# A change to a kernel

A Trainium2 kernel in raw Bass. Each change is traced through the code before it is run; then its result is given, and at the end why.

## The inputs

From the reference program:

~~~python
D_MODEL = 1024
BATCH = 1
SEQ = 512
DEPTH = 1
N_META = 16
BLOCK = 128
PAD = BLOCK - N_META
CHUNK = 64
HG_HEADS = D_MODEL // 128
HG_DK = 128
HG_DV = 128
HG_KDIM = HG_HEADS * HG_DK
HG_WIDTH = HG_HEADS * HG_DV
DA_HEADS = D_MODEL // 128
DA_D = 64
DA_WIDTH = DA_HEADS * 2 * DA_D
ROPE_DIM = DA_D // 4
ROPE_THETA = 500000.0
EPS = 1e-6
PROJ_SIZES = (HG_KDIM, HG_KDIM, HG_WIDTH, HG_WIDTH,
              DA_WIDTH, DA_WIDTH, DA_WIDTH, DA_WIDTH, D_MODEL, D_MODEL)
PROJ_WIDTH = sum(PROJ_SIZES)
kernel_name = "hgrn2_diffattn_gated_hybrid"
_drawn_inputs = setup_inputs
def setup_inputs(seed: int = 0) -> dict:
    key = jax.random.key(seed)
    ks = jax.random.split(key, 14)
    f32 = jnp.float32
    nrm = lambda k, shape, s: jax.random.normal(k, shape, f32) * s
    return {
        "x": nrm(ks[0], (BATCH, SEQ, D_MODEL), 1.0),
        "meta_tokens": nrm(ks[1], (N_META, D_MODEL), 1.0),
        "norm_g": 1.0 + nrm(ks[2], (DEPTH, D_MODEL), 0.02),
        "w_in": nrm(ks[3], (DEPTH, D_MODEL, PROJ_WIDTH), D_MODEL ** -0.5),
        "hg_lb_logits": nrm(ks[4], (DEPTH + 1, HG_KDIM), 0.5),
        "hg_norm_g": 1.0 + nrm(ks[5], (DEPTH, HG_DV), 0.02),
        "da_lambda": nrm(ks[6], (DEPTH, 4, DA_D), 0.1),
        "da_norm_g": 1.0 + nrm(ks[7], (DEPTH, 2 * DA_D), 0.02),
        "w_branch_a": nrm(ks[8], (DEPTH, HG_WIDTH, D_MODEL), HG_WIDTH ** -0.5),
        "w_branch_b": nrm(ks[9], (DEPTH, DA_WIDTH, D_MODEL), DA_WIDTH ** -0.5),
        "w_out": nrm(ks[10], (DEPTH, D_MODEL, D_MODEL), D_MODEL ** -0.5),
        "final_g": 1.0 + nrm(ks[11], (D_MODEL,), 0.02),
    }
def setup_inputs(seed=0):
    import zlib
    import numpy as np
    out = dict(_drawn_inputs(seed))
    spreads = {}
    factors = {'norm_g': 3.44, 'hg_norm_g': 8.0, 'da_norm_g': 8.0, 'final_g': 2.827}
    for name, (base, spread) in spreads.items():
        noise = np.random.default_rng([zlib.crc32(name.encode()), seed]).standard_normal(out[name].shape)
        drawn = base * np.exp(spread * noise) if base else spread * noise
        out[name] = __import__('jax').numpy.asarray(drawn.astype(out[name].dtype))
    for name, factor in factors.items():
        out[name] = (out[name] * factor).astype(out[name].dtype)
    return out
~~~

## The kernel

This version passes the check below. Parts that the changes do not touch are left out, as marked.

~~~python
import numpy as np
import concourse.bass as bass
from concourse import mybir
F32 = mybir.dt.float32
F32R = mybir.dt.float32r
BF16 = mybir.dt.bfloat16
U8 = mybir.dt.uint8
ALU = mybir.AluOpType
ACT = mybir.ActivationFunctionType
AX = mybir.AxisListType
P = 128
D = 1024
SEQ = 512
META = 16
TOK = META + SEQ
KT = D // P
HEADS = D // P
CH = SEQ // P
NT = CH + 1
EPS = 1e-6
LAM_INIT = 0.2
DA_D = 64
SCALE = DA_D ** -0.5
ROPE_DIM = DA_D // 4
ROPE_THETA = 500000.0
NEG = -1e30
HUGE = 3e38
LEVELS = [1 << i for i in range(7)]
X_ORDER = (0, 1, CH, 2, 3)
HQ, HF, HI, HZ, AQ, AK, AV, AZ, GA, GB = (i * D for i in range(10))
UNIT = 1024
BLK = 512
SLOTS = 8
RAW = 2
UNITS = 4
COLS = (HI, HZ, AV, AZ)
PAIRS = ((HF, HQ), (AK, AQ))
PARTS = 7
PER_HEAD = 2 * UNITS + 2 * PARTS
FIRST = 2 * UNITS
GATES = KT - 2
G0 = FIRST + PER_HEAD * HEADS
B0 = G0 + PARTS * GATES
ORDER = [(d, 0) for d in range(4)] + [(d, 1) for d in range(4)] + [(d, j) for d in range(4, KT) for j in range(2)]
BRANCH_UNITS = len(ORDER)
ALL_UNITS = BRANCH_UNITS + 8
Y_BANKS = ((3, 0, 1, 2), (4, 5, 6, 7))
OUT_BANKS = ((3, 4, 0, 5), (1, 6, 2, 7))
SLOTS_A_HEAD = 8 * UNITS + 4 * PARTS
HG_STEPS = ["l1", "l2", "l4", "l8", "l16", "l32", "l64", "keys", "values", "sums", "out", "turn"]
AT_STEPS = ["s0", "s1", "values", "t0", "s2", "a0", "t1", "a1", "t2", "s3", "a2", "t3", "a3", "turn"]
HG, AT = len(HG_STEPS), len(AT_STEPS)
HG_AT = dict(zip(HG_STEPS, (3, 8, 11, 14, 17, 20, 23, 26, 30, 33, 36, 42)))
AT_AT = dict(zip(AT_STEPS, (23, 23, 30, 33, 33, 36, 37, 40, 42, 44, 46, 50, 52, 58)))
# ... lines 55 to 76 left out
def build(nc, x, meta_tokens, norm_g, w_in, lb_logits, hg_norm_g, da_lambda, da_norm_g,
# ... lines 78 to 84 left out
    def at(name, shape, dt, offset):
        size = int(np.prod(shape[1:])) * {BF16: 2, U8: 1}.get(dt, 4)
        return nc.alloc_sbuf_tensor_at(name, shape, dt, offset=offset), offset + (size + 31) // 32 * 32
    base = 16512
    uT_hi, o = at("uT_hi", [P, KT, TOK], F32R, base)
    uT_lo, o = at("uT_lo", [P, KT, TOK], F32R, o)
    t_hi, o = at("t_hi", [P, 4, KT // 2, SEQ // 2], F32R, o)
    t_raw, _ = at("t_raw", [P, 4, KT // 2, SEQ // 2], F32, o)
# ... lines 93 to 134 left out
    kT_hi, o = at("kT_hi", [P, TOK], F32R, o)
    kT_lo, o = at("kT_lo", [P, TOK], F32R, o)
    qT_hi, o = at("qT_hi", [P, SEQ], F32R, o)
    qT_lo, o = at("qT_lo", [P, SEQ], F32R, o)
    region_e = o
    e1, o = at("e1", [P, 2, TOK], F32, o)
    e2, o = at("e2", [P, 2, TOK], F32, o)
    shuf = e2[:, 1, :]
    vT_a, o = at("vT_a", [P, TOK], F32, o)
    vT_b, o = at("vT_b", [P, TOK], F32, o)
    v_a, o = at("v_a", [P, NT, P], F32, o)
    assert o <= 229344
# ... lines 147 to 160 left out
    def cols(n):
        taken[0] += n
        return small[:, taken[0] - n:taken[0]]
# ... lines 164 to 169 left out
    ps = nc.alloc_psum_tensor("ps", [P, 8, 512], F32)
    def bank(i):
        return ps[:, i, :]
    B_HG, B_S, B_T, B_A = 3, 4, 6, 7
    PAIR = ps[:, 0:2, 0:TOK // 2]
    def level_bank(e):
        return B_S + 1 if e in (2, 4) else B_HG
# ... lines 177 to 185 left out
    p1_saved, comb, c11_taken, k_tanh, g_tanh = (sem(n) for n in ("p1_saved", "comb", "c11_taken", "k_tanh", "g_tanh"))
    t1_sum, t3_sum, t_hi_ready, t_ready = sem("t1_sum"), sem("t3_sum"), sem("t_hi_ready"), sem("t_ready")
    t2_sum, t4_sum = sem("t2_sum"), sem("t4_sum")
    oahi_ready, oalo_ready = sem("oahi_ready"), sem("oalo_ready")
    v_pre, a_pre, g_pre, pe_pre = sem("v_pre"), sem("a_pre"), sem("g_pre"), sem("pe_pre")
# ... lines 191 to 208 left out
    def made(h, i):
        return FIRST + PER_HEAD * h + i + 1
    def blk(a, i):
        i %= SLOTS
        return a[:, i // 2, i % 2 * BLK:(i % 2 + 1) * BLK]
    def raw_at(r):
        return w_raw[:, r, :] if r < RAW else w_raw2[:, r - RAW, :]
    def part_src(r, j):
        return (raw_at(r)[:, 0:BLK], raw_at(r)[:, 0:BLK], w_sum[:, :], raw_at(r + 1)[:, 0:BLK],
                raw_at(r)[:, BLK:], raw_at(r + 1)[:, BLK:], raw_at(r)[:, BLK:])[j]
    SUM_OF = {1: 3, 2: 1, 3: 2, 6: 4}
    def unit_hi(act, r, loads, slot, free):
        act.wait_ge(w_loaded[r], 16 * loads)
        if free is not None:
            act.wait_ge(w_used, free)
        act.activation(w_hi[:, slot, :], raw_at(r), ACT.Copy).then_inc(hi_ready, 1)
    def unit_lo(eng, n, r, slot, ready):
        eng.wait_ge(hi_ready, n)
        eng.tensor_tensor(w_lo[:, slot, :], raw_at(r), w_hi[:, slot, :].bitcast(F32), ALU.subtract).then_inc(ready, 1)
    def part_hi(act, q, j, r, loads, i, free):
        if j in SUM_OF:
            act.wait_ge(sums, 4 * q + SUM_OF[j])
        else:
            act.wait_ge(w_loaded[r + 1 if j == 5 else r], 16 * loads)
        act.wait_ge(w_used, free)
        act.activation(blk(w_hi, i), part_src(r, j), ACT.Copy).then_inc(pair_hi, 1)
    def part_lo(eng, q, j, r, i, ready):
        eng.wait_ge(pair_hi, PARTS * q + j + 1)
        eng.tensor_tensor(blk(w_lo, i), part_src(r, j), blk(w_hi, i).bitcast(F32), ALU.subtract).then_inc(ready, 1)
    def walk(t, at_e, *dims):
        return bass.AP(t.tensor, t.offset + at_e, [list(t.ap[0])] + [list(d) for d in dims])
    HALF = SEQ // 2
    def backwards(a, k):
        return walk(a[:, k, :], META + HALF + P - 1, (P, CH // 2), (-1, P))
    def first_half(t, m):
        return walk(t, 0, (HALF + m, 2), (2 * m, HALF // (2 * m)), (1, m))
    def second_half(t, m):
        return walk(t, m, (HALF - m, 2), (2 * m, HALF // (2 * m)), (1, m))
    def hg(h, step):
        return HG * (h + 1) + HG_STEPS.index(step) + 1
    def atn(h, step):
        return AT * (h + 1) + AT_STEPS.index(step) + 1
    def s_from(b):
        return n_keys(0) if b == 1 else 0
    def n_keys(b):
        return META + (b + 1) * P
    def gates_at(d):
        if d == 0:
            return kk[:, META:TOK], walk(q_1[:, 0, :], 0, (1, SEQ))
        if d == 1:
            return kT[:, META:TOK], qT[:, :]
        return tg[:, 2 * d - 4, :], tg[:, 2 * d - 3, :]
    block = nc.Block()
    with block:
        @block.sync
        def _(sp):
            def load(r, src):
                sp.dma_start(raw_at(r).rearrange("p (k n) -> p k n", k=src.shape[1]), src).then_inc(w_loaded[r], 16)
            def columns(h, col, r):
                load(r, w_in[:, :, bass.ds(h * P + col, P)])
            def units_of_head(h):
                sp.wait_ge(lo_ready, UNITS + h + 1)
                sp.sem_inc(slot_free, 1)
                columns(h, AV, 0)
                sp.wait_ge(av_lo, 3 * h + 1)
                sp.sem_inc(slot_free, 1)
                columns(h, AZ, 1)
            def pair_of_head(h, r, h_next, cols):
                if r == 0:
                    sp.wait_ge(av_lo, 3 * h + 2)
                else:
                    sp.wait_ge(pair_lo, PARTS * (2 * h + 1))
                sp.sem_inc(slot_free, 1)
                columns(h_next, cols[0], 0)
                if r == 0:
                    sp.wait_ge(av_lo, 3 * h + 3)
                    sp.sem_inc(slot_free, 1)
                columns(h_next, cols[1], 1)
# ... lines 287 to 348 left out
                        sp.dma_start(x_res[:, i, :], x[i * P:(i + 1) * P, :]).then_inc(xres_loaded, 16)
            for i in range(CH):
                for half, ready in enumerate((y_left, y_right)):
                    sp.wait_ge(ready, i + 1)
                    sp.dma_start(out[i * P:(i + 1) * P, 512 * half:512 * (half + 1)],
                                 y_out[:, i, 512 * half:512 * (half + 1)]).then_inc(stored, 16)
            sp.wait_ge(stored, 16 * 2 * CH)
        @block.gpsimd
        def _(pool):
            pool.memset(half_neg, -0.5).then_inc(g_pre, 1)
            for tail in (pT[:, CH, :], v_b[:, CH, :], v_a[:, CH, :], k_tok[:, CH - 1, :]):
                pool.memset(tail, 0.0).then_inc(g_pre, 1)
            pool.wait_ge(g_pre, 1)
            for n, i in enumerate(X_ORDER):
                m = P if i < CH else META
                pool.wait_ge(x_ms, n + 1)
                pool.tensor_tensor(rstd[0:m, i:i + 1], ms[0:m, i:i + 1], half_neg[0:m, 0:1], ALU.pow) \
                    .then_inc(x_rstd, 1)
            half_1, half_2 = slice(META, META + HALF), slice(META + HALF, TOK)
            k_1, k_2 = slice(0, KT // 2), slice(KT // 2, KT)
            pool.wait_ge(u_ready_lo, NT)
            t3 = t_raw[:, 2, :, :]
            pool.tensor_tensor(t3, uT_hi[:, k_2, half_2].bitcast(F32), uT_hi[:, k_1, half_2].bitcast(F32),
                               ALU.subtract).then_inc(t3_sum, 1)
            pool.wait_ge(t3_sum, 1)
            pool.tensor_tensor(t3, t3, uT_lo[:, k_2, half_2].bitcast(F32), ALU.add).then_inc(t3_sum, 1)
            pool.wait_ge(t3_sum, 2)
            pool.tensor_tensor(t3, t3, uT_lo[:, k_1, half_2].bitcast(F32), ALU.subtract).then_inc(t3_sum, 1)
            def t_low(i, n):
                pool.wait_ge(t_hi_ready, n)
                pool.tensor_tensor(t_lo[:, i, :, :], t_raw[:, i, :, :], t_hi[:, i, :, :].bitcast(F32),
                                   ALU.subtract).then_inc(t_ready, 1)
            pool.wait_ge(t2_sum, 2)
            t4 = t_raw[:, 3, :, :]
            pool.tensor_tensor(t4, uT_hi[:, k_2, half_1].bitcast(F32), t_raw[:, 1, :, :],
                               ALU.subtract).then_inc(t4_sum, 1)
            pool.wait_ge(t4_sum, 1)
            pool.tensor_tensor(t4, t4, uT_lo[:, k_2, half_1].bitcast(F32), ALU.add).then_inc(t4_sum, 1)
            t_low(0, 1)
            t_low(2, 2)
            t_low(1, 3)
            t_low(3, 4)
            def sum_1(r, loads):
                pool.wait_ge(w_loaded[r + 1], 16 * loads)
                pool.tensor_tensor(w_sum[:, :], raw_at(r + 1)[:, 0:BLK], raw_at(r + 1)[:, BLK:], ALU.add) \
                    .then_inc(sums, 1)
            def sum_3(r, loads):
                pool.wait_ge(w_loaded[r], 16 * loads)
                a_21 = raw_at(r + 1)[:, 0:BLK]
                pool.tensor_tensor(a_21, raw_at(r)[:, 0:BLK], a_21, ALU.subtract).then_inc(sums, 1)
            def sum_2(q, r):
                pool.wait_ge(sums, 4 * q + 1)
                a_11 = raw_at(r)[:, 0:BLK]
                pool.tensor_tensor(a_11, w_sum[:, :], a_11, ALU.subtract).then_inc(sums, 1)
            def sum_4(q, r):
                pool.wait_ge(sums, 4 * q + 3)
                a_12 = raw_at(r)[:, BLK:]
                pool.tensor_tensor(a_12, a_12, raw_at(r)[:, 0:BLK], ALU.subtract).then_inc(sums, 1)
            def rstd_pow(n):
                pool.wait_ge(ms_ready, n)
                pool.tensor_tensor(rstd[:, 0:CH], ms[:, 0:CH], half_neg[:, 0:CH], ALU.pow).then_inc(rstd_ready, 1)
            def head(h, last):
                def low(r, j):
                    part_lo(pool, 2 * h + r, j, 0, 2 * UNITS + PARTS * r + j, pair_lo)
# ... lines 413 to 454 left out
        def _(pe):
            def three(dst, w, rhs, start, stop):
                pe.matmul(dst, w[0], rhs[0], start=start, stop=False, skip_group_check=True)
                pe.matmul(dst, w[0], rhs[1], start=False, stop=False, skip_group_check=True)
                return pe.matmul(dst, w[1], rhs[0], start=False, stop=stop, skip_group_check=True)
# ... lines 460 to 474 left out
            def recurrent_out(s, b):
                if s == 1:
                    t = bank(2)[:, b * HALF:(b + 1) * HALF]
                else:
                    t = ps[:, b, b * META:META + HALF]
                return t.rearrange("p (c t) -> p c t", t=P) if b else t
            def recurrent_in(s, b, k):
                if b:
                    return tuple(backwards(a, k) for a in (uT_hi, uT_lo))
                return tuple(a[:, k, META if s == 1 else 0:META + HALF] for a in (uT_hi, uT_lo))
            def section(s, slot, ks):
                for k in ks:
# ... lines 487 to 491 left out
                    elif s % 2 == 0:
                        for b in range(2):
                            rhs = tuple(a[:, k, b * (TOK // 2):(b + 1) * (TOK // 2)] for a in (uT_hi, uT_lo))
                            last = three(PAIR[:, b, :], w, rhs, k == 0, k == KT - 1)
                    else:
                        rhs = tuple(a[:, k, META:TOK] for a in (uT_hi, uT_lo))
                        last = three(bank(2), w, rhs, k == 0, k == KT - 1)
                    if k % 4 == 3:
                        last.then_inc(w_used, 1)
            def unit(h, j, k):
                if k == 0:
                    if j == 0:
                        pe.wait_ge(lo_ready, UNITS + h + 1)
                        pe.wait_ge(c11_taken, 2 * h + 2)
                    else:
                        pe.wait_ge(av_lo, 3 * h + j)
                    if j < 2:
                        pe.wait_ge(comb, 10 * h + 9 + j)
                    else:
                        pe.wait_ge(sec_taken, UNITS * h + UNITS + j - 1)
                section(4 + j, j, [k])
            def part(q, j, half, i, lo_done, meta):
# ... lines 514 to 524 left out
                for k in (2 * half, 2 * half + 1):
                    if j in (0, 4):
                        dst = bank(0)[:, from_:META + HALF]
                        rhs = tuple(a[:, j + k, from_:META + HALF] for a in (uT_hi, uT_lo))
                    elif j == 6:
                        dst = bank(2)[:, 0:HALF]
                        rhs = tuple(a[:, KT // 2 + k, META + HALF:TOK] for a in (uT_hi, uT_lo))
                    else:
                        dst = bank(2 if j == 2 else 1)[:, 0:HALF]
# ... lines 534 to 553 left out
            def half_section(s, half):
                pe.wait_ge(lo_ready, s + 1)
                pe.wait_ge(u_ready_lo, (3, NT)[half])
                for k in range(KT):
                    last = three(recurrent_out(s, half), tuple(a[:, s + 3 & 3, k * P:(k + 1) * P] for a in (w_hi, w_lo)),
                                 recurrent_in(s, half, k), k == 0, k == KT - 1)
                    if half == 1 and k % 4 == 3:
                        last.then_inc(w_used, 1)
# ... lines 562 to 601 left out
            def keys_token_major(h):
                pe.wait_ge(lvl_ready, 7 * h + 7)
                pe.wait_ge(lvl_taken, 7 * h + 7)
                for c in range(CH - 1):
                    pe.transpose(bank(B_HG)[:, c * P:(c + 1) * P],
                                 kk[:, META + c * P:META + (c + 1) * P], ident[:, :])
                pe.transpose(bank(B_HG)[0:META, (CH - 1) * P:], kk[:, 0:META], ident[:, :]).then_inc(hg_done, 1)
            def values_token_major(vT, b, done):
                for c in range(CH):
                    mm = pe.transpose(bank(b)[:, c * P:(c + 1) * P],
                                      vT[:, META + c * P:META + (c + 1) * P], ident[:, :])
                mm.then_inc(done, 1)
            def state_sums(h):
                pe.wait_ge(va_ready, h + 1)
                g = bank(B_HG)
                for c in range(CH - 1):
                    pe.matmul(g[:, (c + 1) * P:(c + 2) * P], k_tok[:, c, :], v_a[:, c, :], start=True, stop=True)
                pe.matmul(g[:, 0:P], k_tok[:, CH - 1, :], v_a[:, CH, :], start=True, stop=True) \
                    .then_inc(hg_done, 1)
            def outputs(h):
                pe.wait_ge(st_ready, h + 1)
                for c in range(CH):
                    dst = bank(B_HG)[:, c * P:(c + 1) * P]
                    pe.matmul(dst, aa[:, c, :], v_a[:, c, :], start=True, stop=False)
                    mm = pe.matmul(dst, qq[:, c * P:(c + 1) * P], st[:, c, :], start=False, stop=True)
                mm.then_inc(hg_done, 1)
            def turn(h, branch, b, done):
                pe.wait_ge(on_ready, 2 * h + 1 + branch)
                for c in range(CH):
                    dst = bank(b)[:, c * P:(c + 1) * P]
                    mm = pe.transpose(dst[:, ::-1] if branch == 0 and c >= CH // 2 else dst, on[:, c, :], ident[:, :])
                mm.then_inc(done, 1)
            def scores(h, b):
# ... lines 635 to 642 left out
                at_k = 0 if b < CH - 1 else META
                half = [slice(comp * DA_D, (comp + 1) * DA_D) for comp in range(2)]
                q_b = slice(b * P, (b + 1) * P)
                def meta(comp):
                    return pe.matmul(bank(B_T)[:, comp * META:(comp + 1) * META], qT[half[comp], q_b],
                                     kT[half[comp], 0:META], start=True, stop=True)
# ... lines 649 to 672 left out
            def attend(h, b):
                pe.wait_ge(pT_ready, 4 * h + b + 1)
                dst = bank(B_A)[:, b * P:(b + 1) * P]
                for j in range(b + 1):
                    pe.matmul(dst, pT[:, j, :], v_b[:, j, :], start=(j == 0), stop=False)
                pe.matmul(dst, pT[:, CH, :], v_b[:, CH, :], start=False, stop=True) \
                    .then_inc(at_done, 1)
# ... lines 680 to 751 left out
            def project(j, c, t):
                for k in range(2):
                    mt = tuple(a[:, 2 * c + k, t * P:(t + 1) * P] for a in (m_hi, m_lo))
                    ws = tuple(a[:, c, 512 * k:512 * (k + 1)] for a in (w_hi, w_lo))
                    last = three(bank(OUT_BANKS[j][t]), mt, ws, c == 0 and k == 0, c == 3 and k == 1)
                return last
# ... lines 758 to 773 left out
        def _(act):
# ... lines 775 to 783 left out
            def square_x(n):
                i = X_ORDER[n]
                m = P if i < CH else META
                act.wait_ge(*((x_loaded[i], 16) if i < CH else (meta_in, 16)))
                if n > 0:
                    act.wait_ge(x_squared, n)
                act.activation(x_sq[0:m, :], x_in[0:m, i, :], ACT.Square, accum_out=ss[0:m, i:i + 1]) \
                    .then_inc(x_squared, 1)
            def turned_x(n):
                i = X_ORDER[n]
                act.wait_ge(x_turned, n + 1)
                if i == CH:
                    act.activation(uT_hi[:, :, 0:META], bank(3)[:, 0:KT * META].rearrange("p (k t) -> p k t", k=KT),
                                   ACT.Copy).then_inc(u_ready_hi, 1)
                    return
                for g in range(2):
                    ins = act.activation(uT_hi[:, 4 * g:4 * g + 4, META + i * P:META + (i + 1) * P],
                                         bank(4 + 2 * (i % 2) + g).rearrange("p (k t) -> p k t", k=4), ACT.Copy)
                ins.then_inc(u_ready_hi, 1)
# ... lines 803 to 820 left out
            pair = lambda t: t.rearrange("p (b t) -> p b t", b=2)
            def first_take(s):
                act.wait_ge(w_used, 2 * s + 2)
                if s == 0:
                    act.activation(kk[:, 0:META], ps[:, 0, 0:META], ACT.Tanh, scale=0.5)
                    act.activation(pair(kk[:, META:]), ps[:, 0:2, META:META + HALF], ACT.Tanh, scale=0.5) \
                        .then_inc(sec_taken, 1)
                    act.sem_inc(c11_taken, 1)
                    act.wait_ge(sec_taken, 1)
                    act.sem_inc(k_tanh, 1)
                elif s == 1:
                    act.activation(q_1[:, :, 0:P], bank(2).rearrange("p (c t) -> p c t", c=CH), ACT.Copy) \
                        .then_inc(sec_taken, 1)
                    act.wait_ge(sec_taken, 2)
                    act.sem_inc(comb, 9)
                elif s == 2:
                    act.activation(pair(kT[:, :]), PAIR, ACT.Copy).then_inc(sec_taken, 1)
                    act.wait_ge(sec_taken, 3)
                    act.sem_inc(c11_taken, 1)
                else:
                    act.activation(qT[:, :], bank(2), ACT.Copy).then_inc(sec_taken, 1)
                    act.wait_ge(sec_taken, 4)
                    act.sem_inc(comb, 1)
            def take(h, s):
# ... lines 845 to 848 left out
                    act.activation(pair(vT_a[:, META:]), ps[:, 0:2, META:META + HALF], ACT.Copy).then_inc(sec_taken, 1)
                elif s == 6:
                    act.wait_ge(at_done, atn(h - 1, "t0"))
                    act.activation(pair(vT_b[:, :]), PAIR, ACT.Copy).then_inc(sec_taken, 1)
                else:
                    act.wait_ge(gate_ready, 2 * h + (2 if s == 5 else 3))
                    act.activation(th_z[:, :], bank(2), ACT.Tanh, scale=0.5)
                    gate, gain = (gate_a, gain_a) if s == 5 else (gate_b, gain_b)
                    act.activation(gate[:, :], bank(2), ACT.Copy, scale=gain).then_inc(sec_taken, 1)
            def t_high(i, sum_, n):
                act.wait_ge(sum_, n)
                act.activation(t_hi[:, i, :, :], t_raw[:, i, :, :], ACT.Copy).then_inc(t_hi_ready, 1)
            act.wait_ge(g_pre, 5)
            unit_hi(act, 1, 2, 2, None)
            first_take(0)
            unit_hi(act, 0, 3, 0, 4)
            first_take(1)
            t_high(0, t1_sum, 3)
            first_take(2)
            t_high(2, t3_sum, 3)
            unit_hi(act, 1, 3, 1, 6)
            first_take(3)
            act.wait_ge(t4_sum, 1)
            t_high(1, t2_sum, 2)
            t_high(3, t4_sum, 2)
            def save_p1(q, used):
                act.wait_ge(w_used, used)
                act.wait_ge(comb, 10 + 5 * q)
                act.activation(p16[:, :], bank(0)[:, META:META + HALF], ACT.Copy).then_inc(p1_saved, 1)
            def gate_11(d, q, used):
                act.wait_ge(w_used, used)
                act.activation(gates_at(d)[0][:, 0:HALF], bank(0)[:, META:META + HALF], ACT.Tanh, scale=0.5) \
                    .then_inc(c11_taken, 1)
            def gate_rest(d, q):
                act.wait_ge(comb, 10 + 5 * q + 5)
                g_a, g_b = gates_at(d)
                act.activation(g_a[:, HALF:], g_a[:, HALF:], ACT.Tanh, scale=0.5)
                act.activation(g_b, g_b, ACT.Tanh, scale=0.5).then_inc(g_tanh, 1)
            def square(h, branch, b, done, step):
                act.wait_ge(done, step)
                act.activation(sq[:, :, :].rearrange("p c d -> p (c d)"), bank(b), ACT.Square) \
                    .then_inc(o_squared, 1)
            def exps(h, b):
                act.wait_ge(nb_ready, 4 * h + b + 1)
                n = n_keys(b)
                for comp in range(2):
                    e, at_nb = (e1, e2)[comp][:, b % 2, 0:n], 2 * (b % 2) + comp
                    act.activation(e, e, ACT.Exp, bias=nb[:, at_nb:at_nb + 1], scale=-1.0,
                                   accum_out=(l_1, l_2)[comp][:, b:b + 1]).then_inc(exp_done, 1)
            def probs_out(h, b):
                act.wait_ge(at_done, atn(h, f"t{b}"))
                if b == 0:
                    act.activation(v_b[0:META, CH, :], bank(B_T)[0:META, 256:256 + P], ACT.Copy)
                act.activation(pT[:, 0:b + 1, :].rearrange("p j q -> p (j q)"), bank(B_T)[:, 0:(b + 1) * P], ACT.Copy)
                act.activation(pT[0:META, CH, :], bank(B_T if b < CH - 1 else B_A)[0:META, 3 * P:], ACT.Copy) \
                    .then_inc(pT_ready, 1)
            def values_out(h, b, v, done, step, ready):
                act.wait_ge(done, step)
                act.activation(v[:, 0:CH, :].rearrange("p c d -> p (c d)"), bank(b), ACT.Copy).then_inc(ready, 1)
            def rotated_hi(h, n):
                act.wait_ge(rotated, 2 * h + n + 1)
                act.activation((kT_hi, qT_hi)[n][:, :], (kT, qT)[n][:, :], ACT.Copy).then_inc(rothi_ready, 1)
            def part_of_head(h, r, j):
                part_hi(act, 2 * h + r, j, 0, UNITS * h + 5 + r, 2 * UNITS + PARTS * r + j, made(h, PARTS * r + j))
            def head(h, last):
                def c_11(r):
                    act.wait_ge(w_used, made(h, 2 * UNITS + PARTS * r + 4))
                    if last:
                        gate_11(r, 2 * h + r, made(h, 2 * UNITS + PARTS * r + 4))
                    elif r == 0:
                        act.wait_ge(hg_done, hg(h, "keys"))
                        act.activation(kk[:, 0:META + HALF], bank(0)[:, 0:META + HALF], ACT.Tanh, scale=0.5) \
                            .then_inc(c11_taken, 1)
                    else:
                        act.wait_ge(at_done, atn(h, "s3"))
                        act.activation(kT[:, 0:META + HALF], bank(0)[:, 0:META + HALF], ACT.Copy) \
                            .then_inc(c11_taken, 1)
                def p_1(r):
                    save_p1(2 * h + r, made(h, 2 * UNITS + PARTS * r))
                def parts(r, *js):
                    for j in js:
                        part_of_head(h, r, j)
# ... lines 931 to 979 left out
            def gate_hi(n, *js):
                r = n % 2 * RAW
                loads = 35 + n // 2 if r == 0 else 1 + n // 2
                for j in js:
                    part_hi(act, 2 * HEADS + n, j, r, loads, 6 + PARTS * n + j, G0 + PARTS * n + j + 1 - SLOTS)
# ... lines 985 to 988 left out
            def branch_hi(u):
                raw = u % 4
                loads = (38 if raw < RAW else 4) + u // 4
                unit_hi(act, raw, loads, u % 4, B0 + 2 * u + 2 - SLOTS)
            def split_hi(branch, e):
                hi, full = ((oa_hi, oa), (ob_hi, ob))[branch]
                act.activation(hi[:, 2 * e:2 * e + 2, :], full[:, 2 * e:2 * e + 2, :], ACT.Copy).then_inc(oahi_ready, 1)
# ... lines 996 to 1017 left out
            def merge_hi(d):
                act.wait_ge(m_sum, d + 1)
                act.activation(m_hi[:, d, :], t_m[:, 0, :], ACT.Copy, scale=0.5).then_inc(mhi_ready, 1)
# ... lines 1021 to 1026 left out
            def square_out(j, t):
                act.wait_ge(o_taken, CH * j + t + 1)
                if j + t > 0:
                    act.wait_ge(o_sq, CH * j + t)
                act.activation(y_sq[:, :], y_out[:, t, 512 * j:512 * (j + 1)], ACT.Square,
                               accum_out=(ss, ss2)[j][:, t:t + 1]).then_inc(o_sq, 1)
            def finish_left(t):
                act.wait_ge(o_gained, t + 1)
                act.wait_ge(o_rstd, t + 1)
                act.activation(y_out[:, t, 0:512], y_out[:, t, 0:512], ACT.Copy, scale=rstd[:, t:t + 1]) \
                    .then_inc(y_left, 1)
# ... lines 1038 to 1043 left out
        def _(dve):
            own = [0]
            def pre(ins):
                own[0] += 1
                ins.then_inc(v_pre, 1)
                return own[0]
            def norm_x(n):
                i = X_ORDER[n]
                m = P if i < CH else META
                dve.wait_ge(x_rstd, n + 1)
                if n == 0:
                    dve.wait_ge(norm_in, 16)
                dve.scalar_tensor_tensor(x_in[0:m, i, :], x_in[0:m, i, :], rstd[0:m, i:i + 1], g_in[0:m, :],
                                         ALU.mult, ALU.mult).then_inc(x_normed, 1)
            def mean_x(n):
                i = X_ORDER[n]
                m = P if i < CH else META
                dve.wait_ge(x_squared, n + 1)
                dve.tensor_scalar(ms[0:m, i:i + 1], ss[0:m, i:i + 1], 1.0 / D, EPS, ALU.mult, ALU.add) \
                    .then_inc(x_ms, 1)
            def turned_x(n):
                i = X_ORDER[n]
                dve.wait_ge(u_ready_hi, n + 1)
                if i == CH:
                    dve.tensor_tensor(uT_lo[:, :, 0:META], bank(3)[:, 0:KT * META].rearrange("p (k t) -> p k t", k=KT),
                                      uT_hi[:, :, 0:META].bitcast(F32), ALU.subtract).then_inc(u_ready_lo, 1)
                    return
                for g in range(2):
                    lo, hi = (a[:, 4 * g:4 * g + 4, META + i * P:META + (i + 1) * P] for a in (uT_lo, uT_hi))
                    ins = dve.tensor_tensor(lo, bank(4 + 2 * (i % 2) + g).rearrange("p (k t) -> p k t", k=4),
                                            hi.bitcast(F32), ALU.subtract)
                ins.then_inc(u_ready_lo, 1)
            mean_x(0)
# ... lines 1077 to 1097 left out
            dve.wait_ge(v_pre, 2)
            pre(dve.tensor_reduce(lam2, lam_pr[:, :, :], AX.X, ALU.add))
            pre(dve.tensor_tensor(e_m, lbt[:, 0:HEADS], lbt[:, HEADS:2 * HEADS], ALU.max))
            dve.wait_ge(v_pre, 4)
            pre(dve.tensor_tensor(e_0, lbt[:, 0:HEADS], e_m, ALU.subtract))
            pre(dve.tensor_tensor(e_1, lbt[:, HEADS:2 * HEADS], e_m, ALU.subtract))
            pre(dve.tensor_scalar(gain_a, lbt[:, 2 * HEADS:2 * HEADS + 1], 0.5, None, ALU.mult))
            pre(dve.tensor_scalar(gain_b, lbt[:, 2 * HEADS + 1:2 * HEADS + 2], 0.5 * (1.0 - LAM_INIT), None, ALU.mult))
            dve.wait_ge(a_pre, 1)
            n = pre(dve.tensor_tensor(neg_lam, lam2[:, 1:2], lam2[:, 0:1], ALU.subtract))
            dve.wait_ge(v_pre, n)
            pre(dve.tensor_scalar(neg_lam, neg_lam, LAM_INIT, None, ALU.subtract))
            dve.wait_ge(g_pre, 5)
            dve.wait_ge(a_pre, 3)
            n = pre(dve.tensor_tensor(e_1, e_0, e_1, ALU.add))
            dve.wait_ge(v_pre, n)
            n = pre(dve.reciprocal(e_m, e_1))
            dve.wait_ge(v_pre, n)
            n = pre(dve.tensor_tensor(e_1, e_0, e_m, ALU.mult))
            dve.wait_ge(v_pre, n)
            pre(dve.tensor_scalar(f_mul, e_1, -0.5, 0.5, ALU.mult, ALU.add))
            n = pre(dve.tensor_scalar(f_neg, e_1, 0.5, -0.5, ALU.mult, ALU.add))
            dve.wait_ge(v_pre, n)
            n = pre(dve.tensor_tensor(f_add, e_1, f_mul, ALU.add))
            dve.wait_ge(v_pre, n)
            unit_lo(dve, 4, 1, 2, lo_ready)
            half_1, half_2 = slice(META, META + HALF), slice(META + HALF, TOK)
            k_1, k_2 = slice(0, KT // 2), slice(KT // 2, KT)
            dve.wait_ge(u_ready_lo, NT)
            t1, t2 = (t_raw[:, i, :, :] for i in range(2))
            dve.tensor_tensor(t1, uT_hi[:, k_1, half_2].bitcast(F32), uT_hi[:, k_1, half_1].bitcast(F32),
                              ALU.subtract).then_inc(t1_sum, 1)
            dve.wait_ge(t1_sum, 1)
            dve.tensor_tensor(t1, t1, uT_lo[:, k_1, half_2].bitcast(F32), ALU.add).then_inc(t1_sum, 1)
            dve.wait_ge(t1_sum, 2)
            dve.tensor_tensor(t1, t1, uT_lo[:, k_1, half_1].bitcast(F32), ALU.subtract).then_inc(t1_sum, 1)
            unit_lo(dve, 5, 0, 0, lo_ready)
            dve.wait_ge(t1_sum, 3)
            dve.tensor_tensor(t2, uT_hi[:, k_2, half_2].bitcast(F32), t1, ALU.subtract).then_inc(t2_sum, 1)
            dve.wait_ge(t2_sum, 1)
            dve.tensor_tensor(t2, t2, uT_lo[:, k_2, half_2].bitcast(F32), ALU.add).then_inc(t2_sum, 1)
            def comb_16(q, used):
                dve.wait_ge(w_used, used)
                dve.wait_ge(p1_saved, q + 1)
                dve.tensor_tensor(p16[:, :], bank(1)[:, 0:HALF], p16[:, :], ALU.add).then_inc(comb, 1)
            def comb_u3(q, used):
                dve.wait_ge(w_used, used)
                dve.wait_ge(comb, 10 + 5 * q + 1)
                dve.tensor_tensor(u3[:, :], bank(1)[:, 0:HALF], p16[:, :], ALU.add).then_inc(comb, 1)
            def comb_22(q, dst):
                dve.wait_ge(comb, 10 + 5 * q + 2)
                add_halves(dst, 2, u3)
            def comb_21(q, used, dst):
                dve.wait_ge(w_used, used)
                add_halves(dst, 1, p16)
            def comb_12(q, used, dst):
                dve.wait_ge(w_used, used)
                add_halves(dst, 2, p16)
            def add_halves(dst, b, with_):
                src = bank(b)[:, 0:HALF]
                if len(dst.shape) == 3:
                    src, with_ = (t.rearrange("p (c t) -> p c t", t=P) for t in (src, with_[:, :]))
                else:
                    with_ = with_[:, :]
                dve.tensor_tensor(dst, src, with_, ALU.add).then_inc(comb, 1)
            t_of, at_ = {1: f[:, META:]}, 0
            for m in (2, 4, 8, 16, 32, 64, 128):
                t_of[m] = tt[:, at_:at_ + SEQ // m]
                at_ += SEQ // m
            to_end = tt[:, TOK - META:TOK]
            OWN = 60
            def head(h, last):
                count = [0]
                def chained():
                    dve.wait_ge(dve_own, OWN * h + count[0])
                def mark(ins):
                    count[0] += 1
                    ins.then_inc(dve_own, 1)
                def chain(ins):
                    mark(ins)
                    chained()
                def used(r, j):
                    return made(h, 2 * UNITS + PARTS * r + j)
                def sum_16(r):
                    comb_16(2 * h + r, used(r, 1))
                def sum_u3(r):
                    comb_u3(2 * h + r, used(r, 3))
                def out_22(r):
                    if last:
                        dst = gates_at(r)[1][:, HALF:]
                    else:
                        dst = walk(q_1[:, CH // 2, :], P - 1, (P + P // 2, CH // 2), (-1, P)) if r == 0 else qT[:, HALF:]
                    if r == 1:
                        dve.wait_ge(at_done, atn(h, "s3"))
                    comb_22(2 * h + r, dst)
                def out_21(r):
                    if last:
                        dst = gates_at(r)[1][:, 0:HALF]
                    else:
                        dst = q_1[:, 0:CH // 2, 0:P] if r == 0 else qT[:, 0:HALF]
                    comb_21(2 * h + r, used(r, 5), dst)
                def out_12(r):
                    if last:
                        dst = gates_at(r)[0][:, HALF:]
                    elif r == 0:
                        dve.wait_ge(hg_done, hg(h, "keys"))
                        dst = walk(kk[:, :], META + HALF + P - 1, (P, CH // 2), (-1, P))
                    else:
                        dst = kT[:, META + HALF:]
                    comb_12(2 * h + r, used(r, 6), dst)
                def gate(branch):
                    dve.wait_ge(sec_taken, UNITS * h + UNITS + 2 + 2 * branch)
                    g = (gate_a, gate_b)[branch][:, :]
                    dve.scalar_tensor_tensor(g, th_z[:, :], 1.0, g, ALU.add, ALU.mult).then_inc(gate_ready, 1)
                first_products = ps[:, B_HG:B_HG + 2, 0:384].rearrange("p b (c t) -> p b c t", c=2)
                def next_level(m):
# ... lines 1214 to 1251 left out
                def step_level(e):
                    next_level(LEVELS[e - 1])
                    take_level(e)
                def norm_sum(branch):
                    if branch == 1:
                        mark(dve.scalar_tensor_tensor(e_l, l_1, EPS, l_1, ALU.mult, ALU.mult))
                    dve.wait_ge(o_squared, 2 * h + branch + 1)
                    chain(dve.tensor_reduce(ss[:, 0:CH], sq[:, :, :], AX.X, ALU.add))
                    if branch == 0:
                        dve.tensor_scalar(ms[:, 0:CH], ss[:, 0:CH], 1.0 / P, EPS, ALU.mult, ALU.add) \
                            .then_inc(ms_ready, 1)
                    else:
                        dve.scalar_tensor_tensor(ms[:, 0:CH], ss[:, 0:CH], 1.0 / P, e_l, ALU.mult, ALU.add) \
                            .then_inc(ms_ready, 1)
                def norm(branch, b):
                    dve.wait_ge(rstd_ready, 2 * h + branch + 1)
                    r = rstd[:, 0:CH].rearrange("p (c a) -> p c a", a=1).to_broadcast([P, CH, P])
                    dve.tensor_tensor(on[:, :, :], bank(b).rearrange("p (c d) -> p c d", c=CH), r,
                                      ALU.mult).then_inc(on_ready, 1)
                def gated(branch):
                    dve.wait_ge(*((hg_done, hg(h, "turn")) if branch == 0 else (at_done, atn(h, "turn"))))
                    out_h = (oa, ob)[branch][:, bass.ds(h, 1), :].rearrange("p a t -> p (a t)")
                    dve.tensor_tensor(out_h, bank((B_HG, B_T)[branch]), (gate_a, gate_b)[branch][:, :], ALU.mult) \
                        .then_inc(og_ready, 1)
                def swap_pairs(t):
                    swap = [i + 8 if i < 8 else i - 8 if i < 16 else i for i in range(32)]
                    mark(dve.stream_shuffle(shuf[:, 0:t.shape[1]], t, swap))
                def turn_pairs(t, lo):
                    n = t.shape[1]
                    chained()
                    dve.tensor_tensor(t, t, rope[:, 0, lo:lo + n], ALU.mult)
                    mark(dve.tensor_tensor(shuf[:, 0:n], shuf[:, 0:n], rope[:, 1, lo:lo + n], ALU.mult))
                def add_pairs(t):
                    chained()
                    return dve.tensor_tensor(t, t, shuf[:, 0:t.shape[1]], ALU.add)
                def rotated_lo(n):
                    dve.wait_ge(rothi_ready, 2 * h + n + 1)
                    return dve.tensor_tensor((kT_lo, qT_lo)[n][:, :], (kT, qT)[n][:, :],
                                             (kT_hi, qT_hi)[n][:, :].bitcast(F32), ALU.subtract)
                def masked(b):
                    n = n_keys(b)
# ... lines 1293 to 1297 left out
                    if b == CH - 1:
                        for comp in range(2):
                            first[comp] = nb_meta[:, comp:comp + 1]
                            mark(dve.tensor_tensor_reduce(
                                e[comp][:, 0:META], bank(B_T)[:, comp * META:(comp + 1) * META], bias[:, 0:META],
                                -SCALE, HUGE, ALU.add, ALU.min, first[comp]))
                        chained()
                        dve.sem_inc(scores_seen, 1)
                    for comp in range(2):
                        at_nb = 2 * (b % 2) + comp
                        ins = dve.tensor_tensor_reduce(
                            e[comp][:, at_k:n], bank(B_S + comp)[:, s_from(b):s_from(b) + m], bias[:, SEQ - m:], -SCALE, first[comp],
                            ALU.add, ALU.min, nb[:, at_nb:at_nb + 1])
                    ins.then_inc(nb_ready, 1)
                def probs(b):
                    n = n_keys(b)
                    p1, p2 = e1[:, b % 2, 0:n], e2[:, b % 2, 0:n]
                    dve.wait_ge(exp_done, 8 * h + 2 * b + 2)
                    chain(dve.reciprocal(r_2, l_2[:, b:b + 1]))
                    chain(dve.scalar_tensor_tensor(c_2, l_1[:, b:b + 1], neg_lam, r_2, ALU.mult, ALU.mult))
                    dve.scalar_tensor_tensor(p1, p2, c_2, p1, ALU.mult, ALU.add).then_inc(p_ready, 1)
                hcol = bass.ds(h, 1)
                dve.wait_ge(k_tanh, h + 1)
                dve.wait_ge(comb, 10 * h + 5)
                dve.wait_ge(hg_done, hg(h - 1, "out"))
                dve.tensor_scalar(f[:, :], kk[:, :], f_mul[:, hcol], f_add[:, hcol], ALU.mult, ALU.add)
                chain(dve.tensor_scalar(kk[:, :], kk[:, :], f_neg[:, hcol], f_mul[:, hcol], ALU.mult, ALU.add))
                odd = walk(q_1[:, 0, :], 1, (2 * (P + P // 2) - 1, 2), (P + P // 2, 2), (2, P // 2))
                dve.tensor_tensor(q_1[:, :, P:].rearrange("p (r i) t -> p r i t", r=2), odd,
# ... lines 1327 to 1356 left out
                for c in range(CH - 1):
                    ins = dve.scalar_tensor_tensor(st[:, c + 1, :], st[:, c, :], t_of[128][:, c:c + 1],
                                                   bank(B_HG)[:, (c + 1) * P:(c + 2) * P], ALU.mult, ALU.add)
                    if c < CH - 2:
                        chain(ins)
                    else:
                        ins.then_inc(st_ready, 1)
                masked(2)
                sum_16(0)
                norm_sum(0)
                probs(2)
                sum_u3(0)
                norm(0, B_HG)
                out_22(0)
                gated(0)
                masked(3)
                out_21(0)
                out_12(0)
                probs(3)
                gate(1)
                sum_16(1)
                if last:
                    gate_low(0, 0)
                norm_sum(1)
                sum_u3(1)
                norm(1, B_A)
                out_22(1)
                if not last:
                    unit_lo(dve, UNITS * h + UNITS + 5, 0, 0, lo_ready)
                out_21(1)
                gated(1)
                out_12(1)
                assert count[0] <= OWN, count
                if count[0] < OWN:
                    dve.sem_inc(dve_own, OWN - count[0])
            def gate_low(n, *js):
                for j in js:
                    part_lo(dve, 2 * HEADS + n, j, n % 2 * RAW, 6 + PARTS * n + j, gate_lo)
            with dve.Fori(0, HEADS - 1) as h:
                head(h, False)
            head(HEADS - 1, True)
            gate_low(0, 1, 4, 5)
            def branch_lo(u):
                unit_lo(dve, UNITS + UNITS * HEADS + u + 1, u % 4, u % 4, lo_ready)
            def split_lo(branch, e):
                lo, full, hi = ((oa_lo, oa, oa_hi), (ob_lo, ob, ob_hi))[branch]
                two = slice(2 * e, 2 * e + 2)
                dve.wait_ge(oahi_ready, 4 * branch + e + 1)
                dve.tensor_tensor(lo[:, two, :], full[:, two, :], hi[:, two, :].bitcast(F32), ALU.subtract) \
                    .then_inc(oalo_ready, 1)
            for n in range(GATES):
                q, at_n = 2 * HEADS + n, G0 + PARTS * n
                g_a, g_b = gates_at(n + 2)
                more = n + 1 < GATES
                comb_16(q, at_n + 2)
                gate_low(n, 6)
                if more:
                    gate_low(n + 1, 0)
                if n < 4:
                    split_lo(0, n)
                comb_u3(q, at_n + 4)
                comb_22(q, g_b[:, HALF:])
                if more:
                    gate_low(n + 1, 1)
                comb_21(q, at_n + 6, g_b[:, 0:HALF])
                if more:
                    gate_low(n + 1, 4, 5)
                comb_12(q, at_n + 7, g_a[:, HALF:])
            for u in range(4):
                branch_lo(u)
            for e in range(4):
                split_lo(1, e)
            def merge(d):
                if d > 0:
                    dve.wait_ge(mlo_ready, d)
                dve.wait_ge(g_tanh, d + 1)
                for b in range(2):
                    if b == 1:
                        dve.wait_ge(w_used, B0 + 2 * ORDER.index((d, 1)) + 2)
                    else:
                        dve.wait_ge(w_used, B0 + 2 * ORDER.index((d, 0)) + 2)
                    dve.scalar_tensor_tensor(t_m[:, b, :], gates_at(d)[b], 1.0, bank(Y_BANKS[b][d % 4]),
                                             ALU.add, ALU.mult).then_inc(y_taken, 1)
                dve.wait_ge(y_taken, 2 * d + 2)
                dve.tensor_tensor(t_m[:, 0, :], t_m[:, 0, :], t_m[:, 1, :], ALU.add).then_inc(m_sum, 1)
            def merge_lo(d):
                dve.wait_ge(mhi_ready, d + 1)
                dve.scalar_tensor_tensor(m_lo[:, d, :], t_m[:, 0, :], 0.5, m_hi[:, d, :].bitcast(F32),
                                         ALU.mult, ALU.subtract).then_inc(mlo_ready, 1)
            for u, (d, j) in enumerate(ORDER):
                branch_lo(u + 4)
                if j == 1:
                    merge(d)
                    merge_lo(d)
            for u in range(BRANCH_UNITS + 4, ALL_UNITS):
                branch_lo(u)
            dve.wait_ge(xres_loaded, 16 * (CH + 1))
            def add_x(j, t):
                if (j, t) == (0, CH - 1):
                    dve.wait_ge(w_used, B0 + 2 * (BRANCH_UNITS + 4))
                else:
                    dve.wait_ge(o_done, t + 1 if j == 0 else CH + t)
                dve.tensor_tensor(y_out[:, t, 512 * j:512 * (j + 1)], bank(OUT_BANKS[j][t]),
                                  x_res[:, t, 512 * j:512 * (j + 1)], ALU.add).then_inc(o_taken, 1)
            def gain_left(t):
                dve.wait_ge(o_sq, t + 1)
                dve.tensor_scalar(ss[:, t:t + 1], ss[:, t:t + 1], 1.0 / D, EPS, ALU.mult, ALU.add) \
                    .then_inc(o_half, 1)
                dve.tensor_tensor(y_out[:, t, 0:512], y_out[:, t, 0:512], g_fin[:, 0:512], ALU.mult) \
                    .then_inc(o_gained, 1)
            def mean(t):
                dve.wait_ge(o_half, t + 1)
                dve.wait_ge(o_sq, CH + t + 1)
                dve.scalar_tensor_tensor(ms[:, t:t + 1], ss2[:, t:t + 1], 1.0 / D, ss[:, t:t + 1], ALU.mult,
                                         ALU.add).then_inc(o_ms, 1)
            def finish_right(t):
                dve.wait_ge(o_rstd, t + 1)
                dve.scalar_tensor_tensor(y_out[:, t, 512:], y_out[:, t, 512:], rstd[:, t:t + 1], g_fin[:, 512:],
                                         ALU.mult, ALU.mult).then_inc(y_right, 1)
# ... lines 1476 to 1483 left out
_INS = ["x", "meta_tokens", "norm_g", "w_in", "hg_lb_logits", "hg_norm_g", "da_lambda", "da_norm_g",
        "w_branch_a", "w_branch_b", "w_out", "final_g"]
def kernel(**inputs):
# ... lines 1487 to 1492 left out
    for name, a in laid.items():
        arrays[f"in_{name}"] = a
        args.append(nc.dram_tensor(f"in_{name}", a.shape, mybir.dt.from_np(a.dtype), kind="ExternalInput").ap())
    args.append(nc.dram_tensor("out_0", (1, SEQ, D), F32, kind="ExternalOutput").ap())
# ... lines 1497 to 1500 left out
~~~

## The check

Each version is built for the chip and then run in the instruction-level simulator with its race detector on. The run must end, and the outputs must be finite and agree with the reference within bounds. A version can fail by a data race, a semaphore race, a deadlock, NaN or inf, wrong values, a read of memory that it has not written, or a refusal by the build. The simulator fills memory that was never written with NaN and refuses most reads of bytes that still belong to an earlier tile.

## Change 1, to the kernel above

~~~diff
--- before.py
+++ after.py
@@ -364,7 +364,7 @@
                 pool.wait_ge(x_ms, n + 1)
                 pool.tensor_tensor(rstd[0:m, i:i + 1], ms[0:m, i:i + 1], half_neg[0:m, 0:1], ALU.pow) \
                     .then_inc(x_rstd, 1)
-            half_1, half_2 = slice(META, META + HALF), slice(META + HALF, TOK)
+            half_2 = slice(META + HALF, TOK)
             k_1, k_2 = slice(0, KT // 2), slice(KT // 2, KT)
             pool.wait_ge(u_ready_lo, NT)
             t3 = t_raw[:, 2, :, :]
@@ -378,14 +378,10 @@
                 pool.wait_ge(t_hi_ready, n)
                 pool.tensor_tensor(t_lo[:, i, :, :], t_raw[:, i, :, :], t_hi[:, i, :, :].bitcast(F32),
                                    ALU.subtract).then_inc(t_ready, 1)
-            pool.wait_ge(t2_sum, 2)
-            t4 = t_raw[:, 3, :, :]
-            pool.tensor_tensor(t4, uT_hi[:, k_2, half_1].bitcast(F32), t_raw[:, 1, :, :],
-                               ALU.subtract).then_inc(t4_sum, 1)
+            t_low(2, 2)
+            pool.wait_ge(t2_sum, 1)
+            t_low(0, 1)
             pool.wait_ge(t4_sum, 1)
-            pool.tensor_tensor(t4, t4, uT_lo[:, k_2, half_1].bitcast(F32), ALU.add).then_inc(t4_sum, 1)
-            t_low(0, 1)
-            t_low(2, 2)
             t_low(1, 3)
             t_low(3, 4)
             def sum_1(r, loads):
@@ -864,13 +860,13 @@
             unit_hi(act, 0, 3, 0, 4)
             first_take(1)
             t_high(0, t1_sum, 3)
+            t_high(2, t3_sum, 3)
             first_take(2)
-            t_high(2, t3_sum, 3)
             unit_hi(act, 1, 3, 1, 6)
-            first_take(3)
             act.wait_ge(t4_sum, 1)
             t_high(1, t2_sum, 2)
             t_high(3, t4_sum, 2)
+            first_take(3)
             def save_p1(q, used):
                 act.wait_ge(w_used, used)
                 act.wait_ge(comb, 10 + 5 * q)
@@ -1124,7 +1120,7 @@
             half_1, half_2 = slice(META, META + HALF), slice(META + HALF, TOK)
             k_1, k_2 = slice(0, KT // 2), slice(KT // 2, KT)
             dve.wait_ge(u_ready_lo, NT)
-            t1, t2 = (t_raw[:, i, :, :] for i in range(2))
+            t1, t2, t4 = (t_raw[:, i, :, :] for i in (0, 1, 3))
             dve.tensor_tensor(t1, uT_hi[:, k_1, half_2].bitcast(F32), uT_hi[:, k_1, half_1].bitcast(F32),
                               ALU.subtract).then_inc(t1_sum, 1)
             dve.wait_ge(t1_sum, 1)
@@ -1136,6 +1132,10 @@
             dve.tensor_tensor(t2, uT_hi[:, k_2, half_2].bitcast(F32), t1, ALU.subtract).then_inc(t2_sum, 1)
             dve.wait_ge(t2_sum, 1)
             dve.tensor_tensor(t2, t2, uT_lo[:, k_2, half_2].bitcast(F32), ALU.add).then_inc(t2_sum, 1)
+            dve.wait_ge(t2_sum, 2)
+            dve.tensor_tensor(t4, uT_hi[:, k_2, half_1].bitcast(F32), t2, ALU.subtract).then_inc(t4_sum, 1)
+            dve.wait_ge(t4_sum, 1)
+            dve.tensor_tensor(t4, t4, uT_lo[:, k_2, half_1].bitcast(F32), ALU.add).then_inc(t4_sum, 1)
             def comb_16(q, used):
                 dve.wait_ge(w_used, used)
                 dve.wait_ge(p1_saved, q + 1)
@@ -1377,10 +1377,10 @@
                 sum_16(1)
                 if last:
                     gate_low(0, 0)
+                sum_u3(1)
                 norm_sum(1)
-                sum_u3(1)
+                out_22(1)
                 norm(1, B_A)
-                out_22(1)
                 if not last:
                     unit_lo(dve, UNITS * h + UNITS + 5, 0, 0, lo_ready)
                 out_21(1)
@@ -1418,12 +1418,16 @@
                 comb_22(q, g_b[:, HALF:])
                 if more:
                     gate_low(n + 1, 1)
+                else:
+                    branch_lo(0)
                 comb_21(q, at_n + 6, g_b[:, 0:HALF])
                 if more:
                     gate_low(n + 1, 4, 5)
+                else:
+                    branch_lo(1)
                 comb_12(q, at_n + 7, g_a[:, HALF:])
-            for u in range(4):
-                branch_lo(u)
+            branch_lo(2)
+            branch_lo(3)
             for e in range(4):
                 split_lo(1, e)
             def merge(d):
~~~

### Trace

1. The diff, hunk by hunk.
 - Pool: the name `half_1` goes.
 - Pool: both `t4` operations and the `t2_sum` >= 2 wait go. The order becomes `t_low(2, 2)`, `t2_sum` >= 1, `t_low(0, 1)`, `t4_sum` >= 1, `t_low(1, 3)`, `t_low(3, 4)`.
 - ACT: `t_high(2, ...)` moves ahead of `first_take(2)`; `first_take(3)` moves behind `t_high(3, ...)`.
 - DVE: `t4` is named, and its two operations with waits on `t2_sum` 2 and `t4_sum` 1 are added.
 - DVE head: `sum_u3(1)` goes before `norm_sum(1)`, `out_22(1)` before `norm(1, B_A)`.
 - DVE gate loop: at n = 5, `branch_lo(0)` goes before `comb_21` and `branch_lo(1)` before `comb_12`; 2 and 3 follow the loop.

2. Does Pool still use `half_1`? Its printed use was `uT_hi[:, k_2, half_1]` and the matching `uT_lo`, both removed. `t3` uses `half_2`, `k_1`, `k_2`. No printed Pool line misses the name.

3. Is `t4` the same value? DVE computes hi[k2, half1] - t2, then adds lo[k2, half1], into `t_raw[:, 3]`. Before the first operation it waits for `t2_sum` 2, raised by the second in-place `t2` operation; before the second it waits for `t4_sum` 1. The Trainium skill says, on the Vector engine, that consecutive instructions do not make a read-after-write safe without a semaphore; both pairs have one. The uT inputs stand behind `u_ready_lo` >= NT. Both inputs are fp32 views in SBUF starting at partition 0, legal for DVE.

4. Can a low write spoil a value still needed? `t_raw` is placed without advancing `o`, so `t_lo` may lie on it; its line is left out. Assume the overlay. `t_low(0)` overwrites t1. Its readers are the third t1 operation and `t_high(0)`, covered through `t_hi_ready`, and the first t2 operation, covered by `t2_sum` >= 1. `t_low(1)` overwrites t2: its readers are `t_high(1)`, covered by `t_hi_ready` 3, and the first t4 operation, covered by `t4_sum` >= 1. `t_low(2)` follows `t_high(2)`, which followed `t3_sum` 3, and nobody else reads t3. `t_low(3)` follows `t_hi_ready` 4, behind `t4_sum` 2. Every overlay hazard has a printed wait.

5. Do the `t_hi_ready` counts still name the right tiles? ACT raises 1 for tile 0, 2 for tile 2, 3 for tile 1, 4 for tile 3: unchanged. Pool asks for 2 before tile 2, then 1 before tile 0, already met. ACT alone raises it; DVE alone now raises `t4_sum` and `t2_sum`.

6. `t_ready` used to mean 0, 2, 1, 3 and now means 2, 0, 1, 3. Could PE take `t_ready` >= 1 as tile 0? The wait is in left-out lines. The printed sums show what each part multiplies: j = 1 takes `raw_at(r)[:, 0:BLK]` after three sums, which is S2 and pairs with t2; j = 2 takes S1 with t1; j = 3 takes S3 with t3; j = 5 pairs with t4. In j order the first tile needed is tile 1, third under both orders, and by then 0 and 2 are done. A count of 3 or 4 covers both orders. The exact wait stays unseen.

7. ACT reordering: is there a cycle? `t_high(2)` needs `t3_sum` 3; Pool needs only `u_ready_lo` for it. `t_high(1)` and `t_high(3)` need DVE's t2 and t4; DVE before them waits for `hi_ready` 5, raised by `unit_hi(act, 0, 3, 0, 4)`, which precedes them on ACT. Nothing DVE runs up to t4 waits for `first_take(3)`. PE's `unit(0, 0, 0)` needs `c11_taken` 2, from takes 0 and 2. `unit(0, 1, 0)`, the next writer of bank 2, waits `comb` >= 10, which only the later `sem_inc(comb, 1)` completes, so bank 2 is not overwritten before qT is taken. DVE's first `comb_16` waits on `p1_saved`, behind `comb` 10. Closed.

8. DVE head, sem counts: `sum_u3` and `out_22` carry no `mark`, so `dve_own` is unchanged. `comb` still goes 16, u3, 22, 21, 12. `out_22(1)` reads bank 2 after `comb` 10+5q+2, with part 2 covered by `w_used` for part 3, and keeps its `s3` wait before writing qT.

9. Could `sum_u3(1)` before `norm_sum(1)` block? It needs part 3 of r = 1. A head has 32 unit slots, then 28 part slots: r = 1, j = 3 falls on 52 and 53. `a3` is at 52, the branch's `turn` at 58, so PE reaches the end of part 3 without the norm. Part 3 writes bank 1, freed by `sum_16(1)`, which still comes first. Its weight block may be refilled once part index 10 of the head is used, part 2 of r = 0 at slots 36 and 37, long before 52. The danger would be Pool placing `rstd_pow` for branch 1 ahead of `low(1, 3)`; Pool's head body is left out. The slack of some 14 slots speaks against such an order. `out_22(1)` before `norm` adds no new waiting beyond `comb` 2.

10. Gate loop at n = 5: `B0` = at_n + 7. Are the w slots free for `branch_lo(0)`? The last parts use blocks (41 + j) mod 8: 1 to 7. Branch unit 0 uses blocks 0 and 1, and `branch_hi(0)` waits B0 - 6 = at_n + 1, part 0 done. Unit 1 uses blocks 2 and 3 and waits at_n + 3, part 2 done. `unit_lo` waits `hi_ready` for its unit, so writing `w_lo` is ordered behind PE. Raw 0 and 1 are not raw 2 and 3 of gate 5. `lo_ready` still rises in unit order.

11. Does a cycle arise there? DVE now needs `branch_hi(0)` before raising `comb` for 21 and `branch_hi(1)` before 12. On ACT, `gate_rest` for q of n = 5 waits 10 + 5q + 5, which needs `comb_12`; if it came before `branch_hi(1)` both would hang. The ACT sequence is left out. The printed conditions of `branch_hi(0)` and `branch_hi(1)` are met by at_n + 3, and `gate_11` by at_n + 5, all before the last combination, so early highs are feasible. PE parts 5 and 6 wait for none of the branch units.

12. Weighing: all printed accesses are ordered, and values are the same arithmetic. The riskiest new access is `t_low(0, 1)` over t1, closed by `pool.wait_ge(t2_sum, 1)`. What remains is a possible hang at the gate-loop tail or in Pool's head order, resting on unseen lines. The forecast is a pass, with a deadlock as the main alternative.

Verdict before the run: it passes the check (chance of passing: 77 in 100).

### Result

The version passed the check.

## Why change 1 passed

A near version failed with a data race:

~~~text
RaceCondition: Single-core race (core 0)
WRITE(t_lo_53) without proper synchronization with prior op READ(t_raw_52) which is DVE instruction #44, but this WRITE is only synchronized with DVE instructions through #42.
Prior Instruction I-4041 : DVE TensorTensor wait:S[t1_sum]>=3 out=[dt.float32@t_raw_52_set+1024:[[4096, 128], [1, 1024]]] in=[dt.float32@uT_hi_49_set+2384:[[4224, 128], [528, 4], [1, 256]], dt.float32@t_raw_52_set:[[4096, 128], [1, 1024]]] op=AluOpType.subtract  update:S[t2_sum]++1
[cut]
~~~

From that version to this one:

~~~diff
--- before.py
+++ after.py
@@ -379,6 +379,8 @@
                 pool.tensor_tensor(t_lo[:, i, :, :], t_raw[:, i, :, :], t_hi[:, i, :, :].bitcast(F32),
                                    ALU.subtract).then_inc(t_ready, 1)
+            t_low(2, 2)
+            pool.wait_ge(t2_sum, 1)
             t_low(0, 1)
-            t_low(2, 2)
+            pool.wait_ge(t4_sum, 1)
             t_low(1, 3)
             t_low(3, 4)
@@ -1376,8 +1378,8 @@
                 if last:
                     gate_low(0, 0)
+                sum_u3(1)
                 norm_sum(1)
-                sum_u3(1)
+                out_22(1)
                 norm(1, B_A)
-                out_22(1)
                 if not last:
                     unit_lo(dve, UNITS * h + UNITS + 5, 0, 0, lo_ready)
@@ -1417,10 +1419,14 @@
                 if more:
                     gate_low(n + 1, 1)
+                else:
+                    branch_lo(0)
                 comb_21(q, at_n + 6, g_b[:, 0:HALF])
                 if more:
                     gate_low(n + 1, 4, 5)
+                else:
+                    branch_lo(1)
                 comb_12(q, at_n + 7, g_a[:, HALF:])
-            for u in range(4):
-                branch_lo(u)
+            branch_lo(2)
+            branch_lo(3)
             for e in range(4):
                 split_lo(1, e)
~~~

The easiest place to break is `t_low(0, 1)`. It writes `t_lo[:, 0]`, and the message shows that this write meets a read of `t_raw`, so the two tensors share bytes. The first t2 operation on DVE reads `t1` from those bytes. `t_low`'s own wait on `t_hi_ready` 1 reaches `t_high(0, t1_sum, 3)`, and through it only the third t1 operation.

In the kernel before the change, Pool's `pool.wait_ge(t2_sum, 2)`, there to start t4, also covered that read. The change moves t4 to DVE and removes this wait. `pool.wait_ge(t2_sum, 1)` replaces it, and the first t2 operation is what raises `t2_sum` to 1.

The near version lacks that line. Its message names I-4041, waiting `S[t1_sum]>=3`, reading `t_raw_52_set` and updating `t2_sum`: exactly this operation. It is DVE #44, while the write is ordered only through #42, likely the third t1 operation.

The added `pool.wait_ge(t4_sum, 1)` has cover already: `act.wait_ge(t4_sum, 1)` stands before `t_high(1, t2_sum, 2)`, so `t_hi_ready` 3 implies the first t4 operation finished. The rule, from the message, is that a write over shared bytes must be ordered after every reader, including readers on another engine.

On a chip. No chip run of this version is shown, and a pass in the simulator leaves that open.

The trace in hindsight. The forecast was right. Step 4 decided it: it assumed the overlay, listed both readers of t1 beyond the `t1_sum` chain, and closed the t2 read with `t2_sum` >= 1. The message confirms the overlay. Step 6 left PE's `t_ready` wait unseen, step 9 guessed Pool's head order from a slack of 14 slots, and step 11 rested on left-out ACT and PE sequences. The pass settles these three doubts for the simulator: no wrong value and no deadlock. The counts in steps 9 and 10 recount correctly: slots 52 and 53 for r = 1, j = 3, `B0` = at_n + 7, and blocks 1 to 7 for the last parts.

To carry over. When work moves off an engine, list the waits that leave with it. For each later write there over shared bytes, check that some wait still covers every reader, not just the producer chain behind the wait next to the write.
